# A change to a kernel

A Trainium2 kernel in Tile for eight cores. Each change is traced through the code before it is run; then its result is given, and at the end why.

## The reference

~~~python
import math
import jax, jax.numpy as jnp
from jax import lax
import numpy as np
D_MODEL = 1024
BATCH = 1
SEQ = 512
DEPTH = 2
MIX_WIDTH = D_MODEL
ATTN_HEADS = 8
ATTN_HEAD_DIM = 64
ATTN_DIM = ATTN_HEADS * ATTN_HEAD_DIM
CONV_DIM = D_MODEL // 4
CONV_WIDTH = 3
POOL_WINDOWS = (2, 4, 8, 16)
N_POOL_GROUPS = len(POOL_WINDOWS)
POOL_DIM = D_MODEL // 4
POOL_GD = POOL_DIM // N_POOL_GROUPS
D_FF = 2816
Q_BLOCK = 128
RMS_EPS = 1e-6
SPLIT_SIZES = (ATTN_DIM, ATTN_DIM, ATTN_DIM, CONV_DIM, CONV_DIM, CONV_DIM, POOL_DIM)
IN_PROJ_WIDTH = sum(SPLIT_SIZES)
SPLIT_POINTS = tuple(int(v) for v in np.cumsum(SPLIT_SIZES)[:-1])
kernel_name = "hybrid_sbattn_shortconv_pool_macaron"
def _rmsnorm(x, g):
    x32 = x.astype(jnp.float32)
    y = x32 * lax.rsqrt(jnp.mean(x32 * x32, axis=-1, keepdims=True) + RMS_EPS)
    return (y * g.astype(jnp.float32)).astype(x.dtype)
def _swiglu(h, w_gate, w_up, w_down):
    return (jax.nn.silu(h @ w_gate) * (h @ w_up)) @ w_down
def _stick_breaking_attention(q, k, v):
    B, S, H, dh = q.shape
    nb = S // Q_BLOCK
    scale = 1.0 / math.sqrt(dh)
    kh = k.transpose(0, 2, 1, 3)
    vh = v.transpose(0, 2, 1, 3)
    q_blocks = q.transpose(0, 2, 1, 3).reshape(B, H, nb, Q_BLOCK, dh).transpose(2, 0, 1, 3, 4)
    k_pos = jnp.arange(S)
    def block(args):
        q_blk, start = args
        q_pos = start + jnp.arange(Q_BLOCK)
        z = jnp.einsum('bhqd,bhkd->bhqk', q_blk, kh).astype(jnp.float32) * scale
        mask = k_pos[None, :] < q_pos[:, None]
        log_keep = jnp.where(mask, jax.nn.log_sigmoid(-z), 0.0)
        between = lax.cumsum(log_keep, axis=3, reverse=True) - log_keep
        a = jnp.where(mask, jnp.exp(jax.nn.log_sigmoid(z) + between), 0.0)
        return jnp.einsum('bhqk,bhkd->bhqd', a.astype(vh.dtype), vh)
    out = lax.map(block, (q_blocks, jnp.arange(nb) * Q_BLOCK))
    return out.transpose(1, 0, 3, 2, 4).reshape(B, S, H * dh)
def _short_conv(gate_b, gate_c, h, conv_w):
    S = h.shape[1]
    u = gate_c * h
    u_pad = jnp.pad(u, ((0, 0), (CONV_WIDTH - 1, 0), (0, 0)))
    y = conv_w[0] * u_pad[:, 0:S] + conv_w[1] * u_pad[:, 1:S + 1] + conv_w[2] * u_pad[:, 2:S + 2]
    return gate_b * y
def _multiscale_pool(p, pool_w, pool_scale):
    B, S, C = p.shape
    p32 = p.astype(jnp.float32).reshape(B, S, N_POOL_GROUPS, POOL_GD)
    cs0 = jnp.pad(jnp.cumsum(p32, axis=1), ((0, 0), (1, 0), (0, 0), (0, 0)))
    count_base = jnp.arange(1, S + 1, dtype=jnp.float32)
    outs = []
    for gi, w in enumerate(POOL_WINDOWS):
        lagged = jnp.pad(cs0[:, :S + 1 - w, gi], ((0, 0), (w - 1, 0), (0, 0)))
        mean = (cs0[:, 1:, gi] - lagged) / jnp.minimum(count_base, w)[None, :, None]
        outs.append(mean - p32[:, :, gi])
    d = jnp.stack(outs, axis=2).astype(p.dtype)
    y = jnp.einsum('bsgc,gcd->bsgd', d, pool_w).reshape(B, S, C)
    return y * pool_scale
def _mixer(h, w_in, conv_w, pool_w, pool_scale, w_out):
    B, S, _ = h.shape
    proj = h @ w_in
    q, k, v, gate_b, gate_c, conv_h, pool_in = jnp.split(proj, SPLIT_POINTS, axis=-1)
    q = q.reshape(B, S, ATTN_HEADS, ATTN_HEAD_DIM)
    k = k.reshape(B, S, ATTN_HEADS, ATTN_HEAD_DIM)
    v = v.reshape(B, S, ATTN_HEADS, ATTN_HEAD_DIM)
    attn = _stick_breaking_attention(q, k, v)
    conv = _short_conv(gate_b, gate_c, conv_h, conv_w)
    pool = _multiscale_pool(pool_in, pool_w, pool_scale)
    return jnp.concatenate([attn, conv, pool], axis=-1) @ w_out
def setup_float32(seed: int = 0) -> dict:
    key = jax.random.key(0)
    ks = jax.random.split(key, 11)
    f32 = jnp.float32
    x = jax.random.normal(ks[0], (BATCH, SEQ, D_MODEL), f32)
    norm_g = 1.0 + 0.05 * jax.random.normal(ks[1], (DEPTH, 6, D_MODEL), f32)
    ffn_w_gate = jax.random.normal(ks[2], (DEPTH, 2, D_MODEL, D_FF), f32) * D_MODEL ** -0.5
    ffn_w_up = jax.random.normal(ks[3], (DEPTH, 2, D_MODEL, D_FF), f32) * D_MODEL ** -0.5
    ffn_w_down = jax.random.normal(ks[4], (DEPTH, 2, D_FF, D_MODEL), f32) * D_FF ** -0.5
    w_in = jax.random.normal(ks[5], (DEPTH, D_MODEL, IN_PROJ_WIDTH), f32) * D_MODEL ** -0.5
    conv_w = jax.random.normal(ks[6], (DEPTH, CONV_WIDTH, CONV_DIM), f32) * CONV_WIDTH ** -0.5
    pool_w = jax.random.normal(ks[7], (DEPTH, N_POOL_GROUPS, POOL_GD, POOL_GD), f32) * POOL_GD ** -0.5
    pool_scale = 1.0 + 0.05 * jax.random.normal(ks[8], (DEPTH, POOL_DIM), f32)
    w_out = jax.random.normal(ks[9], (DEPTH, MIX_WIDTH, D_MODEL), f32) * MIX_WIDTH ** -0.5
    return {"x": x, "norm_g": norm_g, "ffn_w_gate": ffn_w_gate, "ffn_w_up": ffn_w_up,
            "ffn_w_down": ffn_w_down, "w_in": w_in, "conv_w": conv_w, "pool_w": pool_w,
            "pool_scale": pool_scale, "w_out": w_out}
def reference_float32(x, norm_g, ffn_w_gate, ffn_w_up, ffn_w_down, w_in, conv_w, pool_w, pool_scale, w_out):
    for l in range(DEPTH):
        g = norm_g[l]
        f = _swiglu(_rmsnorm(x, g[0]), ffn_w_gate[l, 0], ffn_w_up[l, 0], ffn_w_down[l, 0])
        x = x + 0.5 * _rmsnorm(f, g[1])
        m = _mixer(_rmsnorm(x, g[2]), w_in[l], conv_w[l], pool_w[l], pool_scale[l], w_out[l])
        x = x + _rmsnorm(m, g[3])
        f = _swiglu(_rmsnorm(x, g[4]), ffn_w_gate[l, 1], ffn_w_up[l, 1], ffn_w_down[l, 1])
        x = x + 0.5 * _rmsnorm(f, g[5])
    return x
_drawn_inputs = setup_float32
def setup_float32(seed=0):
    import zlib
    import numpy as np
    out = dict(_drawn_inputs(seed))
    spreads = {}
    factors = {}
    for name, (base, spread) in spreads.items():
        noise = np.random.default_rng([zlib.crc32(name.encode()), seed]).standard_normal(out[name].shape)
        drawn = base * np.exp(spread * noise) if base else spread * noise
        out[name] = __import__('jax').numpy.asarray(drawn.astype(out[name].dtype))
    for name, factor in factors.items():
        out[name] = (out[name] * factor).astype(out[name].dtype)
    return out
def setup_inputs():
    return {k: jnp.asarray(v).astype(jnp.bfloat16) for k, v in setup_float32(0).items()}
def reference(**inputs):
    out = reference_float32(**{k: v.astype(jnp.float32) for k, v in inputs.items()})
    return jax.tree.map(lambda v: v.astype(jnp.bfloat16), out)
~~~

## The kernel

This version passes the check below. Parts that the changes do not touch are left out, as marked.

~~~python
import numpy as np
import ml_dtypes
from concourse import mybir
import concourse.bass as bass
BF = mybir.dt.bfloat16
F32 = mybir.dt.float32
AF = mybir.ActivationFunctionType
ALU = mybir.AluOpType
GROUPS = [list(range(8))]
CORES = ("core_a", "core_b", "hbm")
D = 1024
SEQ = 512
EPS = 1e-6
RC = 128
NCH = SEQ // RC
F = RC // 8
FTS = (128, 128, 96)
NEG = -1.0e6
RS = 6.75
# ... lines 20 to 30 left out
def _tables():
# ... lines 32 to 34 left out
    ident = (s == q).astype(np.float32)
    ones = np.full((128, 128), RS / D, np.float32)
    mask = np.where(q < s, 0.0, NEG).astype(np.float32)
    common = np.concatenate([ident, ones, mask], 1).astype(bf)
    eps = np.zeros((128, 2, F), np.float64)
    for j, k2 in enumerate((4.0, 1.0)):
        eps[1:, j] = np.float64(bf(8 * k2 * EPS))
        eps[0, j] = D * k2 * EPS - eps[1:, j].sum(0)
    common = np.concatenate([common, eps.reshape(128, 2 * F).astype(bf)], 1)
    bands = []
    for w in (2, 4, 8, 16):
        inside = ((s <= q) & (s > q - w)).astype(np.float32)
        first = inside / np.minimum(q + 1, w) - ident
        diag = inside / w - ident
        prev = ((s - 128) > q - w).astype(np.float32) / w
        bands.append(np.stack([first, diag, prev], 1))
# ... lines 51 to 100 stand in the diff
        self.eng, self.cost, self.deps, self.fn = eng, cost, deps, fn
        self.alloc, self.free, self.ready = alloc, free, ready
# ... lines 103 to 109 stand in the diff
        deps = [d for d in deps if d is not None]
        op = Op(eng, cost, deps, fn, alloc, free, ready)
        for d in deps:
            d.users.append(op)
        op.marks = getattr(fn, '__name__', '') in ('sig', 'vcopy', 'ev', 'sq0', 'keep', 'atcopy')
        op.left, op.rank = len(deps), self.rank
        self.ops.append(op)
        return op
    def order(self):
        for op in reversed(self.ops):
            lat = {"AG": 1900, "RS": 3200}.get(op.eng, op.cost + 150)
            op.prio = lat + max([u.prio for u in op.users], default=0.0)
# ... lines 122 to 128 stand in the diff
            if op.free is not None:
                frees.setdefault(op.free, []).append(op)
        avail = [op for op in self.ops if op.left == 0]
        out = []
        while avail:
            can, sends = [], 1e12
            for op in [max(avail, key=lambda o: o.score)] if ORDER else avail:
                unit = {"AG": "POOL", "RS": "POOL", "LD": "DMA"}.get(op.eng, op.eng)
                t = op.ready
                for d in op.deps:
                    t = max(t, d.done + (self.SAME if d.eng == op.eng else self.LAG)[d.eng])
                if op.alloc:
                    tag = op.alloc[0]
                    took = held[tag]
                    if len(took) >= self.rings[tag]:
                        last = frees[took[-self.rings[tag]]]
                        if any(f.done is None for f in last):
                            continue
                        t = max(t, max(f.done for f in last) + 80)
                if op.eng in ("AG", "RS"):
                    sends = min(sends, t)
                if op.eng == "AG":
                    t = max(t, max(engine[unit] + 400, engine["DMA"]) + 320)
                else:
                    t = max(t, engine[unit])
                can.append((t, op))
            if any(op.eng != "LD" for _, op in can):
                can = [(t, op) for t, op in can if op.eng != "LD" or t + 300 < sends]
            assert can, "no operation can start"
            t0 = min(t for t, _ in can)
            t, op = max(((t, op) for t, op in can if t <= t0 + (40 if op.eng in ("PE", "DVE", "ACT") else 0)),
                        key=lambda z: z[1].score)
            avail.remove(op)
            if op.alloc:
                held[op.alloc[0]].append(op.alloc)
            if op.eng == "AG":
                engine["POOL"] = t + 60
                engine["DMA"] = max(t + 400, engine["DMA"]) + 728
                op.done = engine["DMA"] + 330
            elif op.eng == "RS":
                t += 100
                go = max(t + 400, engine["DMA"]) + 320
# ... lines 171 to 176 stand in the diff
                for p in out:
                    if p[1].eng == "ACT" and p[1].marks and p[1].done <= t - 1000:
                        op.gate = p[1]
            else:
                engine[op.eng] = op.done = t + op.cost
            op.t0 = t
            out.append((t, op))
            for u in op.users:
                u.left -= 1
                if u.left == 0:
                    avail.append(u)
        assert len(out) == len(self.ops)
        return [op for _, op in out]
def act(n):
    return 51 + 0.835 * n
def dve(n):
    return 69 + 1.04 * n
def mm(k, n=128):
    return k * n * 0.516
def kernel(tc, ins, outs):
# ... lines 197 to 203 left out
    def name(s):
        uid[0] += 1
        return f"{s}_{uid[0]}"
    def after(dma, ins_):
        if ins_ is not None:
# ... lines 209 to 211 left out
    with tc.sbuf_pool(name="wts", bufs=1) as wp, tc.sbuf_pool(name="acts", bufs=2) as ap, \
            tc.psum_pool(name="ps", bufs=1) as pp, \
            tc.manual_schedule(engines={mybir.EngineType.PE, mybir.EngineType.SP, mybir.EngineType.Pool,
# ... lines 215 to 218 left out
        common = wp.tile([128, 3 * 128 + 2 * F], BF, name="common")
        ident, ones, maskneg = (common[:, j * 128:(j + 1) * 128] for j in range(3))
        epsv = common[:, 384:384 + 2 * F].rearrange("p (a f) -> p a f", f=F)
# ... lines 222 to 226 left out
        def ffn_loads(l, i):
# ... lines 228 to 234 left out
            for w, src in ((wg, ins["ffn_w_gate"]), (wu, ins["ffn_w_up"])):
                v = src[l, i].rearrange("(t p) f -> p t f", p=128)
                for h in range(2):
                    r.append([(w[:, 4 * h:4 * h + 4, 0:352], v[:, 4 * h:4 * h + 4, :])])
            r.append([(wd[:, 0, :], ins["ffn_w_down"][l, i, 0:128, :])])
            r.append([(wd[:, 1, :], ins["ffn_w_down"][l, i, 128:256, :]),
                      (wd[0:96, 2, :], ins["ffn_w_down"][l, i, 256:352, :])])
            return r
        def mix_loads(l):
# ... lines 244 to 250 left out
            src = ins["w_in"][l].rearrange("(t p) c -> p t c", p=128)
# ... lines 252 to 265 left out
        warm = wp.tile([128, 1], F32, name="warm")
# ... lines 267 to 292 left out
        def bank(tag, dt=F32):
            return pp.tile([128, 512 if dt == F32 else 1024], dt, tag=tag, bufs=RINGS[tag], name=name(tag))
        RINGS = {"T": 6, "st": 1}
        plan = Plan(RINGS)
        add = plan.add
        I32 = mybir.dt.int32
        def rsq(y, mp, w, v, dep, free=None):
            n = dve(F)
            d = add("DVE", n, [dep], lambda: nc.vector.tensor_scalar(
                y().bitcast(I32), mp().bitcast(I32), -0.5, RMAGIC, ALU.mult, ALU.add))
            d = add("DVE", n, [d], lambda: nc.vector.tensor_tensor(w(), y(), y(), op=ALU.mult))
            d = add("DVE", n, [d], lambda: nc.vector.tensor_tensor(w(), w(), mp(), op=ALU.mult))
            d = add("DVE", n, [d], lambda: nc.vector.scalar_tensor_tensor(v(), w(), RB, w(), ALU.add, ALU.mult))
            return add("DVE", n, [d], lambda: nc.vector.scalar_tensor_tensor(y(), v(), RD, y(), ALU.add, ALU.mult), free=free)
# ... lines 307 to 311 left out
        gains = add("DVE", dve(96), [gains_ps], lambda: nc.vector.tensor_copy(
            g[:].rearrange("p a t -> p (a t)"), gains_t.ps[:, 0:96]), free=("T", "gains"))
        hT = {}
        arrive = {}
        xn = [wp.tile([128, D], BF, name=f"xn{b}") for b in range(4)]
        ssq = [wp.tile([128, 4], F32, name=f"ssq{b}") for b in range(4)]
        def first_norm(b, at):
# ... lines 319 to 329 left out
            d = add("DVE", 65, [da, dv], lambda: nc.vector.tensor_tensor(m(), m(), w(), op=ALU.add))
            d = add("DVE", 65, [d], lambda: nc.vector.tensor_scalar(m(), m(), RS / D, RS * EPS, ALU.mult, ALU.add))
# ... lines 332 to 334 left out
                halves.append(add("DVE", 230, [d], (lambda h: lambda: nc.vector.tensor_scalar(
                    xn[b][:, h * 512:(h + 1) * 512], xin[:, b, h * 512:(h + 1) * 512], r(), None, ALU.mult))(h)))
            hT[b] = (ap.tile([128, 8, RC], BF, tag=f"hT{b}", name=f"hTi{b}"), None)
            o_ = hT[b][0]
            ends = []
            for t0, t1, eng in ((0, 4, "DVE"), (4, 7, "ACT"), (7, 8, "DVE")):
                tp = {}
                def tr(t0=t0, t1=t1, tp=tp):
                    tp[0] = bank("T", BF)[:, 0:(t1 - t0) * 128].rearrange("p (j q) -> p j q", q=128)
                    for t in range(t0, t1):
                        nc.tensor.transpose(tp[0][:, t - t0, :], xn[b][:, t * 128:(t + 1) * 128], ident)
# ... lines 346 to 348 left out
                    ends.append(add("DVE", dve(128 * (t1 - t0)), [d, gains], (lambda t0, t1, tp: lambda: nc.vector.tensor_tensor(
                        o_[:, t0:t1, :], tp[0], g[:, 0, t0:t1].unsqueeze(2).to_broadcast([128, t1 - t0, 128]), op=ALU.mult))(t0, t1, tp), free=tag))
# ... lines 351 to 357 left out
        msall = wp.tile([128, NCH * F], F32, name="msall")
        ms = [msall[:, c * F:(c + 1) * F] for c in range(NCH)]
        xready, msready = {}, {}
        def residual():
            tmp = {}
            def tr():
                tmp["xp"] = xp = bank("T", BF)[:, 0:512].rearrange("p (j q) -> p j q", q=64)
                for t in range(8):
                    nc.tensor.transpose(xp[:, t, :], xown[:, t * 128:(t + 1) * 128], ident[0:64, 0:64])
            def xcopy():
                return nc.scalar.copy(xall[:].rearrange("p c t f -> p t c f"), tmp["xp"].rearrange("p t (c f) -> p t c f", f=F))
            def sq():
                tmp["xsq"] = wp.tile([128, 8, 64], BF, name="xsq")
                return nc.scalar.activation(tmp["xsq"][:], tmp["xp"], AF.Square)
            def stat():
                tmp["s0p"] = s0p = bank("st")[:, 0:64]
                for t in range(8):
                    nc.tensor.matmul(s0p, ones, tmp["xsq"][:, t, :], start=(t == 0), stop=(t == 7))
            d = add("PE", 500, [], tr, alloc=("T", "xp"), ready=10000)
            s = add("ACT", act(512), [d], sq, free=("T", "xp"))
            d = add("ACT", act(512), [d], xcopy, free=("T", "xp"))
            s = add("PE", 300, [s], stat, alloc=("st", "s0p"))
            s = add("DVE", dve(64), [s], lambda: nc.vector.tensor_scalar(
                msall[:], tmp["s0p"], RS * EPS, None, ALU.add), free=("st", "s0p"))
            for c in range(NCH):
                xready[c], msready[c] = d, s
        prep = {}
        def mix_prep(l, at, fed):
# ... lines 386 to 390 left out
            tmp = {}
            def tr():
                tmp["t"] = t = bank("T", BF)
                nc.tensor.transpose(t[0:64, 0:32], pw[:], ident[0:32, 0:32])
            def fold(h):
                def fn():
                    tmp[h] = u = bank("T")
                    nc.tensor.matmul(u[64:96, :], pwT[:], wpo[:, h * 512:(h + 1) * 512], start=True, stop=True)
                return fn
            d0 = add("DVE", 70, fed, lambda: nc.vector.tensor_copy(pscf[:], psc[:]), ready=at)
            d1 = add("DVE", 70, fed, lambda: nc.vector.tensor_copy(cw[64:96, :], cwr[64:96, :]), ready=at)
            ds = [add("DVE", 80, [d1], (lambda j: lambda: nc.vector.tensor_scalar(
                dg[64:96, j, :], ident[64:96, 64:96], cw[64:96, j:j + 1], None, ALU.mult))(j)) for j in range(3)]
            t = add("PE", 60, fed, tr, alloc=("T", f"pwT{l}"), ready=at)
            t = add("DVE", 100, [t, d0], lambda: nc.vector.tensor_scalar(
                pwT[:], tmp["t"][0:64, 0:32], pscf[:], None, ALU.mult), free=("T", f"pwT{l}"))
            es = []
            for h in range(2):
                m = add("PE", 260, [t], fold(h), alloc=("T", f"wpf{l}{h}"))
                es.append(add("ACT", act(512), [m], (lambda h: lambda: nc.scalar.copy(
                    wo[64:96, h * 512:(h + 1) * 512], tmp[h][64:96, :]))(h), free=("T", f"wpf{l}{h}")))
            prep[l] = (win, wo, dg, ds, es)
        def hk(c, k):
            a, ft = hT[c]
            if ft is None:
                return a[:, k, :].rearrange("p (r f) -> p r f", f=F)
            return a[:].rearrange("p r (f t) -> p t r f", t=8)[:, k] if ft else a[:].rearrange("p r (t f) -> p t r f", t=8)[:, k]
        def hkb(c, k):
            a, ft = hT[c]
            assert ft
            return a[:].rearrange("p r (f t) -> p t (r f)", t=8)[:, k]
        def v3(a):
            return a.rearrange("p (r f) -> p r f", f=F)
        def bc_t(a):
            return a.unsqueeze(1).to_broadcast([128, 8, F])
        def bc_g(n):
# ... lines 427 to 448 stand in the diff
            t = {}
            late = 5600 if (l, i) == (0, 0) else 0
            def gate(ft):
                def fn():
                    if ft == 0:
                        t["g"] = bank("T")[:, 0:3 * RC].rearrange("p (a r) -> p a r", r=RC)
                    for k in range(8):
                        nc.tensor.matmul(v3(t["g"][:, ft, :]), wg[:, k, ft * 128:ft * 128 + 128], hk(c, k),
                                         start=(k == 0), stop=(k == 7))
                return fn
            def up(ft):
                def fn():
                    if ft != 1:
                        t["u", ft] = bank("T")
                    u = t["u", ft // 2 * 2][:, ft % 2 * RC:(ft % 2 + 1) * RC]
# ... lines 464 to 467 left out
            def sig():
                t["sg"] = ap.tile([128, 3, RC], F32, tag=f"sg{c}", bufs=1, name=name("sg"))
                return nc.scalar.activation(t["sg"][:], t["g"], AF.Sigmoid)
            def silu():
                nc.vector.tensor_tensor(t["sg"][:], t["sg"][:], t["g"], op=ALU.mult)
            def mul(a, b):
                def fn():
                    if a == 0:
                        t["h"] = ap.tile([128, 3, RC], BF, tag=f"h{c}", bufs=1, name=name("h"))
                    u = t["u", a][:, 0:(b - a) * RC].rearrange("p (a r) -> p a r", r=RC)
                    nc.vector.tensor_tensor(t["h"][:, a:b], t["sg"][:, a:b], u, op=ALU.mult)
                return fn
            d = arrive[c]
# ... lines 481 to 486 stand in the diff
            for ft in range(3):
                d = [add("PE", mm(8), d, up(ft), alloc=("T", (key, f"u{ft}")) if ft != 1 else None, ready=late and 8500)]
                us += d
            m0 = add("DVE", dve(256), [s, us[1]], mul(0, 2), free=("T", (key, "u0")))
            m1 = add("DVE", dve(128), [m0, us[2]], mul(2, 3), free=("T", (key, "u2")))
            return project_out(key, c, late and 11700, lambda: [(wd[0:m, k, :], t["h"][0:m, k, :]) for k, m in enumerate(FTS)], [m0, m1] + loaded.get(("f", l, i), [])[16:])
        keys = {}
        def mixer(l, c):
            key = ("m", l, c)
            win, wo, dg, dg_ops, wo_ops = prep[l]
            t = {}
            n = RC * (c + 1)
# ... lines 499 to 502 left out
            def qk():
                t["qk"] = ps = bank("T")[:, 0:RC]
                for k in range(8):
                    nc.tensor.matmul(v3(ps), win[:, k, 0:128], hk(c, k), start=(k == 0), stop=(k == 7))
            def qcopy():
                t["q"] = ap.tile([64, RC], BF, tag=f"qT{c}", bufs=1, name=name("qT"))
                nc.scalar.copy(t["q"][:], t["qk"][0:64, :])
            def kcopy():
                nc.scalar.copy(kt[:, c * RC:n], t["qk"][64:128, :])
            def pv():
                t["pv"] = ps = bank("T")[:, 0:RC]
                for k in range(8):
                    nc.tensor.matmul(v3(ps[0:96, :]), win[:, k, 224:320], hk(c, k), start=(k == 0), stop=(k == 7))
            def pvcopy():
                t["vT"] = ap.tile([128, RC], BF, tag=f"vT{c}", bufs=1, name=name("vT"))
                nc.scalar.copy(t["vT"][0:96, :], t["pv"][0:96, :])
            def vtr():
                t["vt"] = ps = bank("T", BF)[:, 0:96]
                nc.tensor.transpose(ps, t["vT"][0:96, :], ident[0:96, 0:96])
            def vcopy():
                return nc.scalar.copy(vt[:], t["vt"])
            def cv():
                t["cv"] = ps = bank("T")[:, 0:RC]
                for k in range(8):
                    nc.tensor.matmul(v3(ps[0:96, :]), win[:, k, 128:224], hk(c, k), start=(k == 0), stop=(k == 7))
            def hcopy():
                t["cb"] = ap.tile([128, RC], F32, tag=f"cb{c}", bufs=1, name=name("cb"))
                nc.scalar.copy(t["cb"][64:128, :], t["cv"][0:64, :])
            def umul():
                nc.vector.tensor_tensor(ub[c][64:96, 2:2 + RC], t["cb"][64:96, :], t["cv"][64:96, :], op=ALU.mult)
            def halo():
                nc.vector.tensor_copy(ub[c + 1][64:96, 0:2], ub[c][64:96, RC:RC + 2])
            def conv():
                t["y"] = ps = bank("T")[:, 0:RC]
                for j in range(3):
                    nc.tensor.matmul(ps[96:128, :], dg[64:96, j, :], ub[c][64:96, j:j + RC], start=(j == 0), stop=(j == 2))
            def cout():
                nc.vector.tensor_tensor(t["mix"][96:128, :], t["y"][96:128, :], t["cb"][96:128, :], op=ALU.mult)
            def z():
                t["z"] = ps = bank("T")
                nc.tensor.matmul(ps[:, 0:n], t["q"][:], kt[:, 0:n], start=True, stop=False)
                nc.tensor.matmul(ps[:, c * RC:n], ident, maskneg, start=False, stop=True)
            def keep():
                t["keep"] = ap.tile([128, n], F32, tag=f"keep{c}", bufs=1, name=name("keep"))
                return nc.scalar.activation(t["keep"][:], t["z"][:, 0:n], AF.Sigmoid, scale=-0.125)
            def sig():
                t["sig"] = ap.tile([128, n], F32, tag=f"sig{c}", bufs=1, name=name("sig"))
                nc.scalar.activation(t["sig"][:], t["z"][:, 0:n], AF.Sigmoid, scale=0.125)
# ... lines 551 to 604 left out
            return project_out(key, c, 0, lambda: [(wo, t["mix"][:])], [o_m, o_p, o_c] + wo_ops)
        def exchange(closed, key, c, gpost, gpre, coef, ft):
# ... lines 607 to 609 left out
            nst = 1 if gpre is None else 3
            def a2a():
                src = srct["src"]
                t["rc"] = rc = ap.tile([128, 8, 8 * F], BF, tag=f"rc{c}", bufs=1, name=name("rc"))
                with tc.collective(replica_groups=GROUPS, shared_outs=[rc[:]], sems=1, stream=f"c{c}") as cc:
                    (recv,) = cc.sems
                    inc = cc.remote_dma_broadcast_einops(
                        rc[:], src[:].rearrange("p r t f -> p r (t f)"), remote_sem=recv, rearrange="R P S E -> S P R E")
                    cc.wait_inc(recv, inc, acquire=[rc[:]], acquire_for_writing=[src[:]])
            def rs():
                src = srct["src"]
                t["redt"] = red = ap.tile([128, 8, F], BF, tag=f"rd{c}", bufs=1, name=name("red"))
                with tc.collective(replica_groups=GROUPS, shared_outs=[red[:]], shared_ins=[src[:]], sems=1, stream=f"c{c}") as cc:
                    (recv,) = cc.sems
                    inc = cc.remote_dma_broadcast_einops(
                        red[:].rearrange("p t f -> p (t f)"), src[:].rearrange("p r t f -> p r (t f)"), remote_sem=recv,
                        reduce="R p S e -> S p e", op=ALU.add)
                    cc.wait_inc(recv, inc, acquire=[red[:]], acquire_for_writing=[src[:]])
                t["red"] = red[:]
            def reduce():
                ps = bank("T")
                for r in range(8):
                    nc.tensor.matmul(ps[:, 0:8 * F], ident, t["rc"][:, r, :], start=(r == 0), stop=(r == 7))
                t["red"] = ps[:, 0:8 * F].rearrange("p (t f) -> p t f", f=F)
            def sq0():
                t["pr"] = ap.tile([128, 3, 8, F], BF, tag=f"pr{c}", bufs=1, name=name("pr"))
                return nc.scalar.activation(t["pr"][:, 0], t["red"], AF.Square, scale=1.0 / coef)
            def fgm():
                t["fg"] = ap.tile([128, 8, F], F32, tag=f"fg{c}", bufs=1, name=name("fg"))
# ... lines 639 to 643 left out
            def stat():
                t["st"] = bank("st")[:, 0:3 * F].rearrange("p (j f) -> p j f", f=F)
                t["sm"] = ap.tile([128, 8, F], F32, tag=f"sm{c}", bufs=1, name=name("sm"))
                for k in range(8):
                    nc.tensor.matmul(t["st"][:, 0:nst, :], ones, t["pr"][:, 0:nst, k, :], start=(k == 0), stop=False)
                nc.tensor.matmul(t["st"][:, 0, :], ones, epsv[:, 0 if coef == 0.5 else 1, :], start=False, stop=True)
            def sm(j):
                return lambda: t["sm"][:, j, :]
            r1, w1, v1, r2, w2, v2, a2 = (sm(j) for j in range(7))
            def m1():
                return t["st"][:, 0, :]
            st = ("st", (key, "st"))
            if key in BY_DMA:
                o_rs = add("RS", 60, src_ops, rs)
                o_0 = add("ACT", act(128), [o_rs], sq0)
                o_fg = add("DVE", dve(128), [o_rs, gains], fgm)
            else:
                tag = ("T", (key, "red"))
                o_rs = add("AG", 60, src_ops, a2a)
                o_rs = add("PE", mm(8), [o_rs], reduce, alloc=tag)
                o_0 = add("ACT", act(128), [o_rs], sq0, free=tag)
                o_fg = add("DVE", dve(128), [o_rs, gains, o_0], fgm, free=tag)
            prods = [o_0]
            if gpre is not None:
                prods.append(add("ACT", act(128), [o_fg, o_0], sq2))
                prods.append(add("DVE", dve(128), [o_fg, o_0, xready[c]], cross))
            o_st = add("PE", 260, prods, stat, alloc=st)
            n = dve(F)
            def new_hn():
# ... lines 673 to 684 stand in the diff
                    a2(), t["st"][:, 2, :], RS, a2(), ALU.mult, ALU.mult))
                o_a = add("DVE", n, [o_a, msready[c]], lambda: nc.vector.tensor_tensor(a2(), a2(), m2[:], op=ALU.add))
                o_w = add("DVE", n, [o_r1, o_st], lambda: nc.vector.scalar_tensor_tensor(
                    w2(), t["st"][:, 1, :], 2.0, r1(), ALU.mult, ALU.mult), free=st)
                o_w = add("DVE", n, [o_w, o_a], lambda: nc.vector.tensor_tensor(m2[:], a2(), w2(), op=ALU.add))
                msready[c] = o_w
                o_r2 = rsq(r2, lambda: m2[:], w2, v2, o_w)
                o_x = add("DVE", dve(128), [o_s, xready[c]], lambda: nc.vector.tensor_tensor(xr[:], xr[:], t["fg"][:], op=ALU.add))
                xready[c] = o_x
                o_xg = add("DVE", dve(128), [o_x], lambda: nc.vector.tensor_tensor(t["fg"][:], xr[:], bc_g(gpre), op=ALU.mult))
                o_hn = add("DVE", dve(128), [o_xg, o_r2], lambda: nc.vector.tensor_tensor(
                    new_hn(), t["fg"][:], bc_t(r2()), op=ALU.mult))
            def ag():
                nxt = ap.tile([128, 8, 8 * F], BF, tag=f"hT{c}", name=name("hT"))
                with tc.collective(replica_groups=GROUPS, shared_outs=[nxt[:]], sems=1, stream=f"c{c}") as cc:
                    (recv,) = cc.sems
                    inc = cc.remote_dma_broadcast_einops(nxt[:], t["hn"][:], remote_sem=recv, repeat="R p e -> S p R e")
                    cc.wait_inc(recv, inc, acquire=[nxt[:]])
# ... lines 703 to 723 stand in the diff
                                       (9.5, ("f", 1, 0), ffn_loads(1, 0)), (13.5, ("m", 1), mix_loads(1)),
                                       (18.5, ("f", 1, 1), ffn_loads(1, 1))):
            loaded[key] = []
            small = []
            for j, p in enumerate(pieces):
                if key[0] == "f" and j < 4:
                    o, i_ = p[0]
                    small += [(270, [(o[:, q:q + 1, :], i_[:, q:q + 1, :])]) for q in range(4)]
                elif key[0] == "f":
                    small += [(370, [(o[:, q:q + 512], i_[:, q:q + 512])]) for o, i_ in p for q in (0, 512)]
                elif j < 7:
# ... lines 735 to 738 left out
            for cost, p in small:
                loaded[key].append(add("LD", cost, [], (lambda p: lambda gate: load(p, gate))(p), ready=at))
                at += spacing
# ... lines 742 to 749 left out
        d = add("DVE", 65, [], lambda: nc.vector.memset(hello[:], 0.0), ready=7600)
        add("AG", 60, [d], greeting)
        for b, at in enumerate((2850, 6300, 9300, 12500)):
            plan.rank = b + 1
            first_norm(b, at)
# ... lines 755 to 757 left out
        for l in range(2):
            for c in range(NCH):
# ... lines 760 to 763 left out
            for c in range(NCH):
                plan.rank += 1
                exchange(mixer(l, c), (l, 1, c), c, l * 6 + 3, l * 6 + 4, 1.0, False)
            for c in range(NCH):
                plan.rank += 1
                exchange(ffn(l, 1, c), (l, 2, c), c, l * 6 + 5, 6 if l == 0 else None, 0.5, l == 1)
        for c in range(NCH):
# ... lines 771 to 774 left out
        idle = pp.tile([128, 512], F32, tag="idle", bufs=1, name="idle")
# ... lines 776 to 781 left out
        for op in plan.order():
            if op.eng == "PE":
                gap = op.done - op.cost - pe_free
                if gap > 250:
                    keep_warm(gap - 100, 0.83 if pe_free < 7000 else 0.53)
                pe_free = op.done
            if op.eng == "LD":
                op.fn(op.gate.inst if op.gate is not None else None)
            else:
                op.inst = op.fn()
~~~

## The check

Each version is built for the chip and then run in the instruction-level simulator with its race detector on. The run must end, and the outputs must be finite and agree with the reference within bounds. A version can fail by a data race, a semaphore race, a deadlock, NaN or inf, wrong values, a read of memory that it has not written, or a refusal by the build. The simulator fills memory that was never written with NaN and refuses most reads of bytes that still belong to an earlier tile. Tile gives a tile its slot at its first write; tiles of one tag take their slots in the order in which the code first writes them, while other ready work may be reordered; a deadlock over slots is found when the kernel is built. The race detector takes semaphore waits and drains, with what follows from them, as order. Queue order serves between TensorE's matmuls and transposes, except in the row-tile case below; on another engine it does not order a compute instruction's write after an earlier compute instruction's read, whatever the distance. It also counts as data races, when nothing orders them, two engines on one PSUM bank and 32-partition quadrant, reads included; two matmuls from different row tiles of one tiling mode into one bank and quadrant; and two Pool instructions in which different Q7 cores both read or both write the same 16 partitions, the cores being counted from each operand's start partition. A wait on an engine's compute instruction covers its earlier compute instructions. Most reads of SBUF or PSUM bytes last written under another tensor's name are refused, padding included.

## Change 1, to the kernel above

~~~diff
--- before.py
+++ after.py
@@ -51,50 +51,50 @@
     bands = np.stack(bands, 0).repeat(2, 0).astype(bf)
     return common, bands
 ORDER = [int(i) for i in """
-108 109 110 111 112 113 0 114 115 1 116 117 118 119 125 121 120 127 126 123 128 124 122 106 129 130 189 107 131 132
-190 133 134 191 135 137 146 147 194 192 195 136 148 149 144 193 196 150 145 140 151 197 138 143 152 198 184 2 142 153
-139 141 3 199 165 4 154 166 5 201 186 156 6 167 200 155 7 229 168 202 169 8 170 157 185 171 163 172 203 230 158 159
-164 231 173 161 174 162 234 175 232 235 160 233 236 10 237 11 204 269 205 13 238 15 206 270 207 14 16 208 18 239 209
-20 215 21 210 216 9 211 241 19 212 240 213 12 218 214 17 176 225 242 24 187 226 25 271 177 243 274 188 272 217 219 275
-273 276 220 277 354 178 221 349 278 182 222 355 180 281 223 350 31 181 183 224 179 30 353 245 244 26 227 279 352 246
-247 282 351 228 309 280 310 283 311 248 312 314 249 255 250 315 313 256 316 251 257 252 317 360 35 253 318 34 258 284
-254 356 29 259 361 319 285 362 27 260 357 265 36 261 287 28 286 266 363 33 321 320 262 23 263 374 264 22 267 375 288
-376 322 358 268 289 377 368 290 359 295 323 291 378 296 292 364 369 297 379 293 370 414 298 365 294 371 299 305 366
-372 416 300 367 306 422 415 301 373 302 382 380 303 423 417 383 304 32 381 307 418 325 324 428 424 308 386 327 326 419
-384 430 429 328 387 420 425 426 329 42 385 431 468 64 330 427 421 331 388 335 432 332 469 434 336 333 470 337 476 338
-433 334 435 339 345 436 477 340 471 346 437 341 478 472 482 342 479 343 440 344 473 438 484 483 41 474 480 441 40 347
-389 390 439 481 348 392 391 485 475 442 393 488 400 486 394 489 401 522 395 487 402 396 397 526 398 524 403 523 399
-490 404 410 527 525 405 491 411 528 406 530 49 535 407 38 444 408 492 443 52 409 536 494 537 48 53 495 47 445 39 493
-412 446 538 531 413 447 529 496 541 448 532 539 449 542 454 533 450 540 455 451 575 456 452 534 453 543 457 464 458
-576 544 465 459 547 460 461 545 37 548 462 577 463 498 56 497 466 580 546 500 467 499 581 578 549 501 579 582 502 508
-615 503 583 509 616 504 584 510 505 617 506 511 507 620 512 50 618 518 513 55 551 587 550 514 57 519 552 553 51 515 46
-585 619 588 61 516 58 517 554 44 520 586 621 555 561 521 556 622 562 589 557 623 558 563 624 559 560 627 564 571 565
-572 625 566 628 567 568 569 655 626 570 573 656 574 591 590 629 657 593 592 594 658 660 601 595 602 661 596 659 662
-597 603 663 695 598 664 599 696 604 600 63 605 611 630 665 43 606 631 45 607 612 62 632 633 667 54 608 666 609 60 610
-68 634 613 668 697 635 614 641 636 700 642 669 637 698 643 638 701 639 699 702 644 640 703 735 645 651 736 704 652 646
-707 647 648 59 649 671 670 82 737 650 708 673 78 653 705 67 672 738 654 674 739 706 740 681 675 741 682 709 676 683
-677 742 678 743 679 775 680 684 776 744 691 685 747 692 686 687 688 70 745 689 76 710 711 748 69 690 713 83 71 693 712
-777 746 694 714 778 780 749 715 721 716 781 779 717 782 722 718 723 783 815 719 784 724 816 720 725 731 785 726 732 74
-727 75 751 750 81 787 728 752 753 786 80 729 730 65 733 817 788 734 754 818 820 789 761 755 821 819 756 822 762 757
-823 758 855 763 824 759 856 764 760 765 827 771 766 772 73 767 77 791 790 825 79 768 793 792 828 66 769 72 770 794 773
-86 826 857 801 795 774 802 860 796 829 803 858 797 798 861 799 859 862 804 800 805 900 863 914 811 806 906 864 915 812
-895 867 807 916 907 808 901 908 90 809 917 896 87 810 830 831 865 868 89 813 897 898 833 832 814 904 899 866 834 918
-905 835 841 909 869 836 902 919 920 842 837 910 843 921 838 922 903 960 839 923 911 844 840 968 845 961 851 962 846
-924 852 912 963 969 847 925 913 964 848 970 85 974 849 97 871 870 972 975 850 88 971 873 926 872 928 94 853 965 927
-973 874 929 976 966 854 930 967 875 932 881 931 980 977 882 933 876 105 978 883 877 1014 91 981 878 879 979 934 884
-1018 880 1016 885 1015 891 982 886 892 1017 1019 983 887 1020 888 1022 1028 889 890 984 1021 893 1029 986 1030 985
-1034 987 894 936 1031 935 1023 988 937 938 1035 1024 1032 939 1025 1033 1026 940 946 1068 941 1027 947 942 1036 948
-943 1070 1072 1069 944 1037 949 945 1071 950 1073 956 92 951 1038 96 990 989 1040 1081 952 84 957 1074 953 1076 95 992
-991 954 99 1041 1083 993 93 1039 98 102 1075 1077 955 1042 994 1082 1087 1000 958 1001 1088 995 1084 1002 996 1085
-1078 997 998 1079 1086 1003 999 1004 1080 1010 1089 1005 959 1043 1044 1006 1011 1090 1045 1007 1046 1091 1008 1093
-1009 1092 100 1047 1012 1121 1094 1054 1013 1048 1122 1055 1049 1056 1050 1095 1051 1123 1052 1057 1053 1126 1058 1124
-1064 1059 1147 1065 1060 1125 1148 1061 1149 1062 1063 1066 1152 1150 1067 1097 1153 1096 1151 1098 1154 1099 1155 103
-1127 101 1156 1128 104 1129 1100 1130 1173 1101 1107 1102 1174 1108 1103 1109 1104 1105 1175 1106 1110 1178 1117 1176
-1111 1118 1157 1112 1113 1177 1159 1114 1158 1115 1116 1119 1133 1160 1120 1131 1161 1134 1179 1132 1180 1181 1135
-1200 1182 1185 1163 1162 1183 1186 1164 1184 1201 1165 1166 1202 1167 1168 1136 1137 1187 1205 1169 1203 1170 1138
-1171 1206 1204 1139 1207 1172 1140 1208 1188 1141 1209 1142 1143 1210 1189 1144 1190 1145 1212 1211 1146 1191 1213
-1231 1192 1233 1193 1232 1194 1227 1214 1234 1229 1228 1195 1230 1196 1215 1197 1198 1216 1199 1218 1217 1219 1220
-1221 1222 1235 1223 1237 1224 1236 1225 1238 1226 1241 1239 1242 1240
+109 108 110 111 112 113 0 114 115 1 116 117 118 119 121 120 125 127 126 124 128 123 122 106 129 130 189 107 131 132
+190 133 134 191 135 136 146 137 194 147 192 138 140 148 193 144 195 141 145 142 149 184 139 143 196 2 197 185 150 3
+229 186 151 198 4 152 166 230 165 5 199 153 6 154 167 155 7 156 201 8 168 200 169 9 170 171 157 10 202 172 231 173 11
+175 158 234 203 232 235 174 233 236 237 159 238 163 176 162 164 241 160 177 161 16 204 12 205 269 20 242 17 207 270 15
+206 21 208 14 239 19 215 209 22 216 210 18 211 271 212 240 13 213 24 274 214 272 218 243 225 275 226 273 276 277 178
+182 187 179 278 183 354 181 281 188 180 350 349 217 351 352 219 28 353 355 309 220 29 244 245 282 221 30 310 247 27
+222 246 32 223 279 224 25 227 228 248 280 311 249 255 250 314 256 283 251 312 257 252 253 315 313 316 258 254 259 317
+364 265 318 360 260 365 266 319 261 40 262 361 362 263 34 284 285 264 42 321 286 287 267 320 26 288 268 322 363 295
+368 289 374 296 290 323 297 375 291 366 356 376 369 367 358 292 370 357 414 293 377 359 298 380 294 372 299 371 305
+415 422 381 300 373 416 306 378 301 417 423 302 379 418 36 303 428 424 39 304 325 324 382 307 429 35 426 327 326 430
+419 383 308 328 420 386 427 421 431 384 387 434 329 425 432 335 33 435 330 41 385 336 331 468 337 332 23 433 333 476
+388 338 469 334 470 339 436 345 340 477 471 346 437 341 472 478 482 342 479 343 438 473 344 440 484 483 480 441 474
+347 37 475 439 485 488 390 389 348 489 486 481 442 392 391 487 393 394 490 400 522 395 401 491 396 402 397 494 398 523
+403 492 399 524 495 530 404 410 405 493 525 411 406 57 407 531 526 443 444 496 535 408 532 409 446 445 533 412 527 537
+536 447 528 529 541 454 542 538 455 448 497 498 539 413 449 456 499 500 540 450 534 451 452 31 543 457 453 38 575 458
+464 43 544 459 63 465 545 460 49 547 461 546 576 55 462 463 46 548 466 577 467 501 549 578 580 502 508 503 581 579 504
+582 509 583 615 510 505 584 506 616 511 507 512 585 518 513 48 519 64 550 514 551 587 515 58 553 552 586 516 50 517 53
+520 554 588 617 521 561 555 620 562 556 589 618 563 557 558 621 559 619 622 564 560 623 655 571 624 656 572 565 627
+566 567 44 568 76 590 591 625 47 569 628 593 52 570 62 573 592 657 626 574 594 658 660 629 595 601 596 659 661 602 662
+597 603 598 663 695 599 664 604 600 696 605 611 606 665 612 51 607 608 61 630 631 667 609 45 633 666 610 54 613 632 56
+697 668 614 634 698 700 669 635 641 636 699 701 642 702 637 643 638 703 735 639 704 640 736 644 651 645 705 652 646 75
+647 78 648 670 671 737 59 649 706 673 60 650 707 672 653 66 738 654 674 739 708 740 675 681 676 741 709 682 677 683
+678 742 679 743 775 680 744 691 776 684 692 685 747 686 687 688 72 689 777 73 710 711 748 69 690 713 745 70 693 77 712
+778 714 694 779 746 780 715 721 781 749 716 722 717 723 782 718 783 815 719 724 784 725 816 720 726 731 787 727 732
+728 729 65 785 730 71 750 751 788 67 733 753 817 752 734 786 754 818 820 789 755 761 756 819 821 757 822 762 823 855
+758 763 824 759 856 760 764 771 827 765 81 772 790 791 83 68 766 793 857 792 74 828 767 80 768 860 769 82 858 770 79
+861 773 859 794 774 825 863 795 801 796 862 802 797 826 803 84 798 799 99 910 864 829 804 800 906 895 911 896 805 811
+867 898 897 812 908 907 806 899 807 865 808 868 809 810 813 909 866 914 831 830 814 900 912 920 869 915 901 833 832
+922 904 921 913 834 916 905 923 926 902 835 841 960 927 836 917 842 903 837 843 838 924 964 839 961 962 844 840 925
+845 918 851 965 928 846 963 852 88 929 847 919 968 89 870 848 871 974 91 932 849 873 87 975 930 850 976 90 933 966 86
+872 97 853 967 977 969 874 931 854 980 970 881 978 981 875 972 971 934 882 979 876 883 877 973 982 878 879 1014 983
+880 884 984 891 885 1015 986 892 1016 985 886 1022 887 888 987 1017 889 890 94 1018 1023 893 1028 988 936 1024 935
+1019 1030 1026 1029 1020 937 1021 1025 938 1034 1031 939 1035 1027 940 1032 946 941 947 1033 942 948 894 943 990 989
+944 1036 949 991 992 950 1037 945 993 951 85 956 1038 952 92 1068 994 957 1039 96 953 1000 98 954 1040 995 1069 1001
+93 955 1076 1070 996 1002 95 958 1041 997 1071 998 1077 959 1003 1042 1072 999 1081 1078 1004 1010 1079 1005 1073 1083
+1082 1074 1121 1075 1087 1006 1122 1080 1088 1084 1123 1007 1011 1085 102 1008 1124 1009 1126 1044 105 1086 1012 1125
+1127 1043 1013 1045 1046 1089 1129 1128 1090 1047 101 1130 1091 103 1048 1093 1054 1092 1049 100 1149 1055 1050 1056
+104 1051 1094 1052 1150 1053 1057 1151 1064 1095 1058 1065 1154 1059 1152 1060 1061 1155 1062 1153 1156 1063 1157 1131
+1066 1158 1133 1096 1097 1067 1132 1099 1098 1161 1134 1100 1135 1162 1177 1107 1101 1108 1178 1102 1109 1103 1104
+1179 1105 1110 1106 1182 1111 1180 1117 1112 1183 1118 1113 1181 1184 1136 1114 1137 1138 1115 1185 1159 1116 1139
+1186 1140 1119 1189 1141 1160 1142 1120 1143 1144 1187 1163 1145 1190 1146 1206 1188 1207 1147 1208 1211 1209 1212
+1148 1164 1165 1229 1210 1213 1214 1166 1215 1191 1237 1167 1218 1168 1169 1222 1170 1219 1171 1216 1172 1223 1220
+1173 1217 1192 1221 1174 1224 1193 1175 1194 1195 1196 1197 1198 1176 1225 1199 1200 1201 1226 1202 1227 1228 1203
+1238 1230 1204 1231 1232 1233 1234 1235 1205 1236 1239 1240
 """.split()]
 class Op:
     def __init__(self, eng, cost, deps, fn, alloc, free, ready):
@@ -103,7 +103,7 @@
         self.users, self.left, self.prio, self.done, self.inst, self.gate = [], 0, 0.0, None, None, None
 class Plan:
     SAME = {"PE": 0, "ACT": 130, "DVE": 127, "POOL": 130}
-    LAG = {"PE": 197, "ACT": 200, "DVE": 180, "AG": 0, "RS": 0, "LD": 0, "POOL": 200}
+    LAG = {"PE": 197, "ACT": 200, "DVE": 180, "AG": 0, "RS": 0, "LD": 0, "POOL": 200, "OUT": 0}
     def __init__(self, rings):
         self.ops, self.rings, self.rank = [], rings, 0
     def add(self, eng, cost, deps, fn, alloc=None, free=None, ready=0):
@@ -122,7 +122,7 @@
         place = {id(self.ops[i]): -j for j, i in enumerate(ORDER)}
         for op in self.ops:
             op.score = place[id(op)] if ORDER else op.prio - 1e6 * op.rank
-        engine = {"PE": 0.0, "ACT": 0.0, "DVE": 0.0, "POOL": 0.0, "DMA": 0.0}
+        engine = {"PE": 0.0, "ACT": 0.0, "DVE": 0.0, "POOL": 0.0, "DMA": 0.0, "OUT": 0.0}
         held = {t: [] for t in self.rings}
         frees = {}
         for op in self.ops:
@@ -171,6 +171,9 @@
                 engine["POOL"] = go + 60
                 engine["DMA"] = max(go + 400, engine["DMA"]) + 1456
                 op.done = engine["DMA"] + 330
+            elif op.eng == "OUT":
+                engine["OUT"] = t + 60
+                engine["DMA"] = op.done = max(t + 900, engine["DMA"]) + 760
             elif op.eng == "LD":
                 engine["DMA"] = t + op.cost
                 op.done = t + op.cost + 2500
@@ -427,22 +430,24 @@
             return g[:, n, :].unsqueeze(2).to_broadcast([128, 8, F])
         def project_out(key, c, at, parts, deps):
             tmp, ends = {}, []
-            for t0 in (0, 4):
+            wide = 2 if key == ("f", 1, 1, NCH - 1) else 4
+            for t0 in range(0, 8, wide):
                 def dn(t0=t0):
                     if "src" not in tmp:
                         tmp["src"] = ap.tile([128, 8, 8, F], BF, tag=f"src{c}", bufs=1, name=name("src"))
-                    tmp[t0] = ps = bank("T")[:].rearrange("p (t r) -> p t r", r=RC)
+                    tmp[t0] = ps = bank("T")[:, 0:wide * RC].rearrange("p (t r) -> p t r", r=RC)
                     ws = parts()
-                    for j in range(4):
+                    for j in range(wide):
                         for k, (w, r) in enumerate(ws):
                             nc.tensor.matmul(ps[:, j, :], w[:, (t0 + j) * 128:(t0 + j + 1) * 128], r,
                                              start=(k == 0), stop=(k == len(ws) - 1))
                 def ev(t0=t0):
-                    o = tmp["src"][:, :, t0:t0 + 4, :].rearrange("p r t f -> p t r f")
-                    return nc.scalar.copy(o, tmp[t0][:].rearrange("p t (r f) -> p t r f", f=F))
-                d = add("PE", mm(4 * (3 if key[0] == "f" else 1)), deps, dn, alloc=("T", (key, t0)), ready=at)
-                ends.append(add("ACT", act(512), [d], ev, free=("T", (key, t0))))
+                    o = tmp["src"][:, :, t0:t0 + wide, :].rearrange("p r t f -> p t r f")
+                    return nc.scalar.copy(o, tmp[t0].rearrange("p t (r f) -> p t r f", f=F))
+                d = add("PE", mm(wide * (3 if key[0] == "f" else 1)), deps, dn, alloc=("T", (key, t0)), ready=at)
+                ends.append(add("ACT", act(wide * RC), [d], ev, free=("T", (key, t0))))
             return tmp, ends
+        sigmoids = []
         def ffn(l, i, c):
             key = ("f", l, i, c)
             wg, wu, wd = W["f", l, i]
@@ -481,6 +486,7 @@
             for ft in range(3):
                 d = [add("PE", mm(8), d + loaded.get(("f", l, i), [])[0:8], gate(ft), alloc=("T", (key, "g")) if ft == 0 else None, ready=late)]
             s = add("ACT", act(384), d, sig)
+            sigmoids.append(s)
             s = add("DVE", dve(384), [s], silu, free=("T", (key, "g")))
             us = []
             d = arrive[c] + d + loaded.get(("f", l, i), [])[8:16]
@@ -673,12 +679,25 @@
                 t["hn"] = ap.tile([128, 8 * F], BF, tag=f"hn{c}", bufs=1, name=name("hn"))
                 a = t["hn"][:]
                 return a.rearrange("p (f t) -> p t f", t=8) if ft else a.rearrange("p (t f) -> p t f", t=8)
-            o_r1 = rsq(r1, m1, w1, v1, o_st, free=st if gpre is None else None)
+            if key == (1, 2, NCH - 1):
+                d = add("ACT", 1300, sigmoids, lambda: nc.scalar.activation(warm[:], warm[:], AF.Sqrt))
+                d = add("ACT", act(F), [o_st, d], lambda: nc.scalar.activation(w1(), m1(), AF.Sqrt, scale=1.0 / RS), free=st)
+                o_r1 = add("DVE", 169, [d], lambda: nc.vector.reciprocal(r1(), w1()))
+            else:
+                o_r1 = rsq(r1, m1, w1, v1, o_st, free=st if gpre is None else None)
             o_s = add("DVE", dve(128), [o_r1], lambda: nc.vector.tensor_tensor(
                 t["fg"][:], t["fg"][:], bc_t(r1()), op=ALU.mult))
             if gpre is None:
                 o_hn = add("DVE", dve(128), [o_s, xready[c]], lambda: nc.vector.tensor_tensor(
                     new_hn(), xr[:], t["fg"][:], op=ALU.add))
+                def turn():
+                    t["tp"] = bank("T", BF)[:, 0:128]
+                    nc.tensor.transpose(t["tp"], t["hn"][:], ident)
+                def turned():
+                    t["hn"] = ap.tile([128, 128], BF, tag=f"hr{c}", bufs=1, name=name("hr"))
+                    nc.scalar.copy(t["hn"][:], t["tp"])
+                o_hn = add("PE", 66, [o_hn], turn, alloc=("T", (key, "tp")))
+                o_hn = add("ACT", act(128), [o_hn], turned, free=("T", (key, "tp")))
             else:
                 o_a = add("DVE", 169, [o_st], lambda: nc.vector.reciprocal(a2(), m1()))
                 o_a = add("DVE", n, [o_a, o_st], lambda: nc.vector.scalar_tensor_tensor(
@@ -703,21 +722,8 @@
                 hT[c] = (nxt, ft)
             arrive[c] = [add("AG", 60, [o_hn], ag)]
         def final(c):
-            t = {}
-            for h in range(2):
-                def tr(h=h):
-                    t[h] = bank("T", BF)[:, 0:512].rearrange("p (k q) -> p k q", q=128)
-                    for k in range(4):
-                        nc.tensor.transpose(t[h][:, k, :], hkb(c, 4 * h + k), ident)
-                def ev(h=h):
-                    t["o", h] = o = ap.tile([128, 4, 128], BF, tag=f"fo{c}{h}", bufs=1, name=name("fo"))
-                    if h == 0:
-                        nc.scalar.copy(o[:], t[h])
-                    else:
-                        nc.vector.tensor_copy(o[:], t[h])
-                    nc.sync.dma_start(out=out[0, c * RC:(c + 1) * RC, h * 512:(h + 1) * 512], in_=o[:].rearrange("p t q -> p (t q)"))
-                d = add("PE", mm(4), arrive[c], tr, alloc=("T", f"fin{c}{h}"))
-                add("DVE" if h else "ACT", dve(512) if h else act(512), [d], ev, free=("T", f"fin{c}{h}"))
+            add("OUT", 0, arrive[c], lambda: nc.sync.dma_start(
+                out=out[0, c * RC:(c + 1) * RC, :].rearrange("(r f) (t q) -> (f t) r q", f=F, q=128), in_=hT[c][0][:]))
         loaded = {}
         at, spacing = 11800, 400
         for plan.rank, key, pieces in ((1.5, ("m", 0), mix_loads(0)), (5.5, ("f", 0, 1), ffn_loads(0, 1)),
~~~

### Trace

1. Hunks in order.
 - `ORDER`: a new list whose last entry is 1240; the old one reached 1242.
 - `LAG`, `engine` and a new branch in `order()`: a pseudo-engine `"OUT"`.
 - `project_out`: `wide` is 2 for key `("f",1,1,3)`, otherwise 4. This touches tag `T` and `src3`.
 - `ffn`: each call appends its sigmoid op to `sigmoids`.
 - `exchange`, key `(1,2,3)`: `rsq` becomes a warm Sqrt, a Sqrt and a reciprocal, on `warm`, `sm3` and `st`.
 - `exchange` with `gpre is None`: new ops `turn` and `turned`, with one `T` slot and a new tag `hr{c}`.
 - `final`: two transposes, two copies and two DMAs become one DMA from `hT[c]`.

2. Does `ORDER` still match the op count? `place` needs an entry for every op, or `place[id(op)]` raises KeyError. The last FFN goes from 2 to 4 blocks, giving +4. `turn` and `turned` over four chunks give +8. `rsq` (5 ops) becomes 3, giving -2. `final` drops from 4 ops to 1 per chunk, giving -12. The net is -2, so the highest index is 1240, as listed.

3. Do the indices mean what the list assumes? Counting back: `final` is 1237..1240. Chunk 3 of the last FFN and its exchange occupy 1206..1236:
 - gates 1206-1208, `sig` 1209, `silu` 1210, ups 1211-1213, muls 1214-1215;
 - blocks and copies 1216..1223, a2a 1224, reduce 1225, sq0 1226, fg 1227, stat 1228;
 - warm Sqrt 1229, Sqrt 1230, reciprocal 1231, o_s 1232, o_hn 1233, turn 1234, turned 1235, ag 1236.
 The list has 1229 shortly after 1209, and it ends `1231 1232 1233 1234 1235 1205 1236 1239 1240`. The numbering fits. Dependences are kept anyway, because only ops with `left == 0` enter `avail`.

4. Can `assert can` fire, or the `T` ring of 6 block? Only the best available op is tried, so a `T` op must find its slot freed. The late `T` allocations in list order are 1211, 1213, 1218, 1222, 1216, 1220, 1192 (chunk 2 reduce), 1174 (chunk 1 turn), 1225, 1203 (chunk 2 turn), 1234.
 - 1192 takes the slot of 1211, freed by 1214, which stands earlier.
 - 1174 takes that of 1213, freed by 1215, earlier.
 - 1225 takes that of 1218, freed by 1219, earlier.
 - 1203 takes that of 1222, freed by 1223, earlier.
 - 1234 takes that of 1216, freed by 1217, earlier.
 The a2a 1224 follows 1217, 1219, 1221 and 1223. Ring `st` has one slot: chunk 3's stat 1228 stands after 1200, the last `rsq` op of chunk 2. The tail is feasible. The middle of the list was not replayed by hand; the same simulation would refuse it with the assertion.

5. The `"OUT"` engine. `unit` falls through to `"OUT"`, which is in `engine`. The dep is an `AG` op, and `LAG["AG"]` exists. `SAME["OUT"]` would be needed only for an OUT op that depends on another OUT op, and none does. `op.done` is set. Emission takes the `else` branch, `op.inst = op.fn()`. Nothing is missing.

6. `project_out` with `wide = 2`. t0 is 0, 2, 4, 6. The bank slice `[:, 0:256]` becomes `[128,2,128]`, and w columns run `(t0+j)*128`: 0 and 128 first, 512 and 640 at t0=4, 768 and 896 last. `src[:, :, t0:t0+2, :]` covers t=0..7 exactly once. The list runs t0=2 first (1218); `"src" not in tmp` makes whichever block runs first create it. Does `start=True` for j=1 in the same bank hurt j=0? The Trainium skill's PSUM page says a `first_mm` clears bits over the bank and leaves the data, and group j=0 has ended by then. For `wide = 4` the slice is the full 512 columns, as before; `tmp[t0]` is already an access pattern, so dropping `[:]` alters nothing.

7. Scale of the Sqrt path. `ones` holds RS/D and the eps matmul adds RS·k2·EPS, so m1 = RS·M. What does `rsq` return? `first_norm` feeds it RS·(mean+EPS) and multiplies x by the result directly, so it returns 1/sqrt(m1/RS). The new path gives sqrt(m1·(1/RS)) and then its reciprocal: the same number. The factor 0.5 still comes from `scale=1.0/coef` and the factor 4 in eps.

8. Operands there. ScalarE may read PSUM, and `w1()` is fp32 in SBUF. `free=st` now sits on the only remaining reader of `st`, since `nst` is 1 and `o_r1` reads SBUF. `r1` is written by the reciprocal before `o_s` reads it. Is `warm` initialised before `activation(warm, warm, Sqrt)`? Its writers are in lines left out, which cannot be settled here; its result feeds nothing printed. Later copies need no particular table set, and all 16 FFN sigmoids precede the switch through `sigmoids`.

9. `turn`. `new_hn` is called with `ft` true: `l == 1` at the caller. So hn is `[128, (f t)]` with F=16, t=8, giving 128 columns. The transpose of a bf16 `[128,128]` writes a bf16 bank slice at unit step, even length and full partitions, so every pair is an aligned word. Result: partition f·8+t, column q = feature within tile t. `turned` rebinds `t["hn"]` only after `turn` has been emitted, because it depends on it, and `ag`, which depends on `turned`, then broadcasts `hr{c}`. Is `hr` overwritten while remote sends read it? Each `hr{c}` is written once, so no reuse exists.

10. The output DMA. `nxt[:, r, :]` holds core r's `[(f t), q]`. The destination row is c·128 + r·16 + f, column t·128 + q. In DRAM f steps 1024 and t steps 128 with count 8; 8·128 = 1024, so `(f t)` merges to one step of 128, count 128; r steps 16384, q steps 1. Both sides are `[128, 8, 128]`, and each element is named once. Does the grouping of separated dims build? `hkb` already grouped `(r f)` across t under the same stride condition. The SBUF partition is dim 0 alone.

11. Waits removed and added. The old reads of `nxt` were TensorE transposes; the DMA now follows `cc.wait_inc(recv, inc, acquire=[nxt[:]])` as a traced reader of that tile, so Tile places the wait. `hT[c][0]` is looked up when the lambda runs, after `ag` has set `hT[c]`: 1237 stands after chunk 0's ag 1147, and 1240 after 1236. No later tile takes that slot.

12. Space: `hr` adds 4 tags × 2 × 256 B = 2 KiB; the eight `fo` tags release 8 × 2 × 1024 B = 16 KiB. This shrinks.

13. Weighing. No fault was found in the printed lines. The riskiest new access is the direct DMA out of `hT[c]` in `(f t) r q` order; it closes by 8·128 = 1024 and by the `acquire` on `nxt`. What remains open is the unseen initial value of `warm` and the unreplayed middle of `ORDER`. The forecast is that the version passes.

Verdict before the run: it passes the check (chance of passing: 87 in 100).

### Result

The version passed the check.

## Why change 1 passed

A near version gave wrong values:

~~~text
AssertionError: relative error 7.718448e-02 > 2e-2
assert 0.07718448043325134 < 0.02
~~~

From that version to this one:

~~~diff
--- before.py
+++ after.py
@@ -682,5 +682,5 @@
             if key == (1, 2, NCH - 1):
                 d = add("ACT", 1300, sigmoids, lambda: nc.scalar.activation(warm[:], warm[:], AF.Sqrt))
-                d = add("ACT", act(F), [o_st, d], lambda: nc.scalar.activation(w1(), m1(), AF.Sqrt), free=st)
+                d = add("ACT", act(F), [o_st, d], lambda: nc.scalar.activation(w1(), m1(), AF.Sqrt, scale=1.0 / RS), free=st)
                 o_r1 = add("DVE", 169, [d], lambda: nc.vector.reciprocal(r1(), w1()))
             else:
~~~

The place most easily broken is the new norm factor for key `(1, 2, NCH - 1)`. `ones` holds `RS / D`, and the `epsv` matmul adds RS·k2·EPS, so `m1()` is 6.75 times the value whose reciprocal square root is wanted (the mean square plus EPS, times 4 because `coef` is 0.5). The replaced `rsq` took that factor out; its constants are not printed, but `first_norm` forms RS times the mean plus RS·EPS and multiplies `xin` by `r()` with no further correction. A plain Sqrt and reciprocal do not take it out. The line that does is `nc.scalar.activation(w1(), m1(), AF.Sqrt, scale=1.0 / RS)`: the Trainium skill's ScalarE page gives an ACTIVATE as func(scale·in + bias).

The near version differs only by lacking that `scale`. There `r1()` is too small by sqrt(6.75), about 2.60, so chunk 3's last FFN branch shrinks to about 0.385 of its size. The values stay finite, and the message reports relative error 7.718448e-02 against 2e-2. A rough estimate agrees: a branch of rms 0.5 loses 0.615 of itself in a quarter of the rows of an output of rms about 2, which gives about 0.077 if the error is norm-based.

The output DMA holds too: 8·128 = 1024 lets `(f t)` merge, and `acquire=[nxt[:]]` makes the DMA wait for the broadcast.

On a chip. No chip run of this version is shown, and a pass in the simulator leaves that open.

The trace in hindsight. The forecast was right. Step 7 decided it: it found `m1()` to be RS·M and that `scale=1.0 / RS` cancels this, which is exactly the line the near version lacks. It inferred what `rsq` returns from `first_norm`, whose call of `rsq` is left out; the near run bears the inference out.

Three counts in the trace are false. Step 1 says "two transposes" in `final`; there were two PE ops of four transposes each, eight in all. Step 2's op counts are unaffected. Step 11 gives chunk 0's `ag` the index 1147; the order of the list shows 1149 to 1151 as chunk 1's gates, so 1147 is chunk 0's `turned` and its `ag` is 1148. The conclusion holds, since 1237 stands after 1148 as well. Step 12 counts two buffers per tag, but `hr{c}` and the `fo` tags are made with `bufs=1`: 1 KiB is added and 8 KiB released, so the space still shrinks.

Step 3 rests on `BY_DMA`, which is not printed, though the id count fits.

The pass settles in the simulator both doubts left open in step 13: the initial value of `warm` raised no refusal or NaN, and the unreplayed middle of `ORDER` built.

To carry over. When a fitted reciprocal square root is replaced by Sqrt and reciprocal, trace which constant scale its input carries and check that the new instruction's `scale` takes it out.
